# A change to a kernel

A Trainium2 kernel in raw Bass for eight cores. Each change is traced through the code before it is run; then its result is given, and at the end why.

## The inputs

From the reference program:

~~~python
D_MODEL = 2048
BATCH = 4
SEQ = 2048
DEPTH = 2
DEC_BATCH = 32
DEC_SEQ = 16
PAST_LEN = 1024
Q_BLOCK = 128
HEAD_DIM = 128
FOX_HEADS = 8
SB_HEADS = 8
FOX_WIDTH = FOX_HEADS * HEAD_DIM
SB_WIDTH = SB_HEADS * HEAD_DIM
N_AB = 4 * FOX_WIDTH + 4 * SB_WIDTH + FOX_HEADS
MLP_EXPAND = 2
C_WIDTH = MLP_EXPAND * D_MODEL
C_GROUPS = 16
C_GROUP_DIM = C_WIDTH // C_GROUPS
C_CHUNK = 128
RMS_EPS = 1e-6
LN_EPS = 1e-5
FORGET_BIAS = 2.0
ATTN_SCALE = HEAD_DIM ** -0.5
def setup_inputs(seed: int = 0) -> dict:
    key = jax.random.key(seed)
    ks = jax.random.split(key, 20)
    nrm = lambda k, shape, scale: jax.random.normal(k, shape, jnp.float32) * scale
    kv_shape = (DEC_BATCH, PAST_LEN, FOX_HEADS, HEAD_DIM)
    sb_shape = (DEC_BATCH, PAST_LEN, SB_HEADS, HEAD_DIM)
    return {
        'x_prompt': nrm(ks[0], (BATCH, SEQ, D_MODEL), 1.0),
        'x_sample': nrm(ks[1], (DEC_BATCH, DEC_SEQ, D_MODEL), 1.0),
        'cache_fox_k': nrm(ks[2], kv_shape, 1.0),
        'cache_fox_v': nrm(ks[3], kv_shape, 1.0),
        'cache_fox_logf': jax.nn.log_sigmoid(FORGET_BIAS + nrm(ks[4], (DEC_BATCH, PAST_LEN, FOX_HEADS), 1.0)),
        'cache_sb_k': nrm(ks[5], sb_shape, 1.0),
        'cache_sb_v': nrm(ks[6], sb_shape, 1.0),
        'norm0_g': 1.0 + nrm(ks[7], (D_MODEL,), 0.02),
        'w_in0': nrm(ks[8], (D_MODEL, N_AB), D_MODEL ** -0.5),
        'b_forget': FORGET_BIAS + nrm(ks[9], (FOX_HEADS,), 0.1),
        'w_out0': nrm(ks[10], (FOX_WIDTH + SB_WIDTH, D_MODEL), (FOX_WIDTH + SB_WIDTH) ** -0.5),
        'norm1_g': 1.0 + nrm(ks[11], (D_MODEL,), 0.02),
        'w_in1': nrm(ks[12], (D_MODEL, 3 * C_WIDTH), D_MODEL ** -0.5),
        'sgu_ln_g': 1.0 + nrm(ks[13], (C_WIDTH,), 0.02),
        'sgu_ln_b': nrm(ks[14], (C_WIDTH,), 0.02),
        'w_sp': nrm(ks[15], (C_GROUPS, C_CHUNK, C_CHUNK), C_CHUNK ** -0.5),
        'b_sp': 1.0 + nrm(ks[16], (C_GROUPS, C_CHUNK), 0.1),
        'w_out1': nrm(ks[17], (C_WIDTH, D_MODEL), C_WIDTH ** -0.5),
        'final_g': 1.0 + nrm(ks[18], (D_MODEL,), 0.02),
    }
~~~

## The kernel

This version passes the check below. Parts that the changes do not touch are left out, as marked.

~~~python
import numpy as np
from contextlib import ExitStack
import concourse.bass as bass
import concourse.mybir as mybir
from concourse.bass_utils import run_bass_kernel_spmd
F32 = mybir.dt.float32
BF16 = mybir.dt.bfloat16
F16 = mybir.dt.float16
AF = mybir.ActivationFunctionType
ALU = mybir.AluOpType
AX = mybir.AxisListType
D = 2048
# ... lines 13 to 17 left out
NTOK = 2112
NOWN = 1088
# ... lines 20 to 33 left out
NAT_OWN = tuple(range(8)) + (16,)
# ... lines 35 to 37 left out
PROJ += [("V", 0, i_) for i_ in range(17)] + [("Q", hh_, c_) for hh_ in range(2) for c_ in range(3)]
GATES = [("G", 0, 2), ("G", 1, 2), ("G", 0, 1), ("G", 0, 0), ("G", 1, 1), ("G", 1, 0)]
SLAB_OF = {"K": 0, "O": 0, "V": 1, "Q": 2, "G": 3}
def proj_cols(kind, i):
    if kind in "OV":
        return 256
    if kind in "QG":
        return QCH[i][1] - QCH[i][0]
    return 100 if kind == "X" else 512
def with_gates(tiles):
    total = sum(proj_cols(k, i) for k, a, i in tiles)
    out, done, gates = [], 0, list(GATES)
    for t in tiles:
        while gates and done >= 0.4 * total * (6 - len(gates)) / 6:
            out.append(gates.pop(0))
        out.append(t)
        done += proj_cols(t[0], t[2])
    return out + gates
GROUPS = [(1, 0), (1, 2), (1, 4), (1, 6), (0, 0), (0, 2), (0, 4), (0, 6)]
NSB = 4
SB_ORDER = [(512, pp) for pp in range(7, -1, -1)] + [(0, pp) for pp in range(3, -1, -1)]
FOX_ORDER = [(512, pp) for pp in range(8)] + [(0, pp) for pp in range(4)]
def steps_of(order):
    out = []
    for hh in range(2):
        for k, (base, pp) in enumerate(order):
            out.append(("p", hh, base, pp))
            if k % 6 == 5:
                out.append(("c", 2 * hh + k // 6, 0, 0))
    return out
STEPS = {1: steps_of(SB_ORDER), 0: steps_of(FOX_ORDER)}
NSTEP = 28
def step_lo(base, pp):
    return max(pp * 128, base) - base
def step_cols(st):
    return 512 - step_lo(st[2], st[3]) if st[0] == "p" else 256
TILE = []
PLAN = {}
STREAM_TILE = {}
def gate_chunks(base):
    return (1, 2) if base else (0, 1)
def new_tile(kind, g, a, i):
    TILE.append((kind, g, a, i))
    return ("tile", len(TILE) - 1)
PLAN[-1] = []
first_q_ = [("Q", hh_, c_) for hh_ in range(2) for c_ in range(3)]
for p_ in range(18):
    if p_ < 17:
        PLAN[-1].append(("N", p_))
# ... lines 87 to 89 left out
    if p_ in (5, 9):
        PLAN[-1].append(new_tile("X", 0, 0, (p_ - 5) // 4))
    PLAN[-1].append(new_tile("V", 0, 0, i_))
    if i_ in NAT_OWN:
        PLAN[-1].append(new_tile("O", 0, 0, i_))
    if i_ == 9:
        PLAN[-1].append(new_tile("X", 0, 0, 2))
    if 8 <= i_ <= 13:
        PLAN[-1].append(new_tile(*first_q_[i_ - 8][:1], 0, *first_q_[i_ - 8][1:]))
    if i_ in (13, 14):
        PLAN[-1].append(new_tile("K", 0, i_ - 13, 2))
PLAN[-1] += [("L", 0), new_tile("K", 0, 0, 3), new_tile("K", 0, 1, 3), ("L", 1)]
GATE_OF = {}
# ... lines 103 to 109 stand in the diff
    ev_ = []
    done_ = 0
    upto_ = 0
    for s_ in range(NSTEP + lag_):
        if s_ < NSTEP:
            ev_.append(("Z", s_))
        for part_ in range(2):
            upto_ += weight_[s_] / 2
            while todo_ and done_ < total_ * upto_ / sum(weight_):
                k_, a_, i_ = todo_.pop(0)
                ev_.append(new_tile(k_, g_ if k_ == "G" else g_ + 1, a_, i_))
                done_ += proj_cols(k_, i_)
                if k_ == "G":
                    GATE_OF[g_, a_, i_] = ev_[-1][1]
            if part_ == 0 and s_ + 2 < NSTEP and steps_[s_ + 2][0] == "c":
                for hh_ in range(2):
                    ev_.append(new_tile("T", g_, steps_[s_ + 2][1], hh_))
            if part_ == 0 and not m_ and s_ + 2 < NSTEP and steps_[s_ + 2][0] == "p" and steps_[s_ + 2][3] == 0:
                ev_.append(new_tile("F", g_, steps_[s_ + 2][1], steps_[s_ + 2][2]))
            if part_ == 0 and s_ == NSTEP - 1 and g_ < 7 and GROUPS[g_ + 1][0] == 0:
                ev_.append(new_tile("F", g_ + 1, 0, 512))
            if part_ == 0 and m_ and 1 <= s_ <= NSTEP:
                ev_.append(("C", s_ - 1))
            if part_ == 1 and s_ >= lag_:
                ev_.append(("V", s_ - lag_))
                k_, hh_, b_, pp_ = steps_[s_ - lag_]
                assert all((g_, h_, 2) in GATE_OF for h_ in range(2)) if k_ == "c" else (
# ... lines 137 to 142 stand in the diff
    kind, g, a, i = TILE[T]
# ... lines 144 to 150 stand in the diff
GROUP_END = {}
CACHE_TILE = {}
OUT_TILES = []
GATE_NO = {}
for T_, (k_, g_, a_, i_) in enumerate(TILE):
    if k_ == "X":
        GROUP_END[g_] = max(GROUP_END[g_], T_)
    if k_ in SLAB_OF:
        SLAB_END[4 * g_ + SLAB_OF[k_]] = T_
        if k_ != "G":
            GROUP_END[g_] = T_
    if k_ == "T":
        CACHE_TILE[4 * g_ + a_, i_] = T_
    if k_ == "O" or (k_ == "V" and i_ in NAT_OWN):
        OUT_TILES.append(T_)
    if k_ == "G":
        GATE_NO[T_] = len(GATE_NO)
PROMPT_NO = {}
# ... lines 169 to 171 left out
for g_ in range(8):
    base_g = g_ if g_ < NSB else g_ - NSB
    pn_ = 24 * base_g
    for s_, (k_, hh_, b_, pp_) in enumerate(STEPS[GROUPS[g_][0]]):
        if k_ == "p":
            PROMPT_NO[g_, s_] = pn_
            pn_ += 1
sum_, sum1_, last_ = 0, 0, None
for g_ in range(NSB):
    for s_, (k_, hh_, b_, pp_) in enumerate(STEPS[1]):
        if k_ != "p":
            continue
        PRIOR[g_, s_] = last_
        if pp_ > 0:
            sum_ += 1
            if pp_ < (7 if b_ else 3):
                sum1_ += 1
        SUM_NO[g_, s_] = sum_
        SUM1_NO[g_, s_] = sum1_
        last_ = NSTEP * g_ + s_
# ... lines 192 to 195 left out
SLAB_V1 = 32
assert all(SLAB_END[n_] < SLAB_END[n_ + 1] for n_ in range(31) if n_ % 4 != 3 and n_ > 2)
GATE_TILE = [T_ for T_ in range(len(TILE)) if TILE[T_][0] == "G"]
OUT_NO = {T_: n_ for n_, T_ in enumerate(OUT_TILES)}
STREAM_DONE = [T_ for T_ in range(len(TILE)) if TILE[T_][0] == "S"]
FROW_TILE = {(g_, a_, i_): T_ for T_, (k_, g_, a_, i_) in enumerate(TILE) if k_ == "F"}
# ... lines 202 to 207 stand in the diff
    def din(name, shape):
        return nc.dram_tensor(name, list(shape), F32, kind="ExternalInput").ap()
    def dout(name, shape):
        return nc.dram_tensor(name, list(shape), F32, kind="ExternalOutput").ap()
    xall = din("xall", [NTOK, D])
    ck = [din("cfk", [4096, 1024]), din("csk", [4096, 1024])]
# ... lines 214 to 240 left out
    with st:
        arena = st.enter_context(nc.sbuf_tensor("arena", [128, ARENA // 4], F32))
        banks = [st.enter_context(nc.psum_tensor(f"bank{i}", [128, 512], F32)) for i in range(8)]
        def sem(name):
            return st.enter_context(nc.semaphore(name))
# ... lines 246 to 258 left out
        class Region:
            def __init__(self, top, end=ARENA):
                self.top, self.end = top, end
            def take(self, shape, dt):
# ... lines 263 to 265 left out
                assert self.top <= self.end, (shape, self.top, self.end)
# ... lines 267 to 273 left out
        ones_b = cst_b[:, B_ONES, :]
# ... lines 275 to 290 left out
        mixT = main.take([128, 16, NOWN], BF16)
# ... lines 292 to 295 left out
        KT = [main.take([128, 2, NTOK], BF16) for _ in range(2)]
        mark0 = main.top
        rC = Region(mark0)
        Vg = [rC.take([128, 17, 256], BF16) for _ in range(2)]
# ... lines 300 to 307 left out
        rowg = rC.take([128, 32], F32)
        end_off = rC.top
        ubuf = [rC.take([128, 512], F32) for _ in range(2)]
        abuf = [[rC.take([128, 512], BF16) for _ in range(2)] for _ in range(2)]
        sums_off = rC.top
        spb = [[rC.take([128, 512], F16) for _ in range(2)] for _ in range(2)]
# ... lines 314 to 319 stand in the diff
            raw = Vg[1].rearrange("p a b -> p (a b)") if n == 1 else slab_raw[n % NSLAB]
            if n == 0:
                raw = mixT.rearrange("p a b -> p (a b)")[:, 6 * D:8 * D]
            return raw[:, 0:rows * ncols].rearrange("p (c n) -> p c n", c=rows)
        def wait_slab_used(pool, n):
            if n < SLAB_V1:
                pool.wait_ge(s_pt, SLAB_END[n] + 1)
# ... lines 327 to 339 left out
        def load_first_v(pool):
            src = w_in0.rearrange("(c p) n -> p c n", p=128)
            v = slab_view(1, 16, 264)
            m, h0 = GROUPS[0]
            c0 = m * 4096 + 2048 + h0 * 128
# ... lines 345 to 351 left out
        def load_group_slab(pool, n):
            g, j = divmod(n, 4)
            m, h0 = GROUPS[g]
            slab_load(pool, n, w_in0, m * 4096 + (1024, 2048, 0, 3072)[j] + h0 * 128, 256)
        s_v1 = sem("v1_tile_made")
        s_uz = sem("uz_chunk_made")
        s_pt = sem("proj_tile_made")
# ... lines 359 to 366 left out
        xt = [mixT.rearrange("p a b -> p (a b)")[:, 2 * D * k:2 * D * (k + 1)].bitcast(F32) for k in range(3)]
        xn = [KT[1].rearrange("p a b -> p (a b)")[:, k * D:(k + 1) * D] for k in range(2)]
# ... lines 369 to 440 left out
        def act_norm0(act, p):
            for k in ((0, 1) if p == 0 else (p + 1,)):
# ... lines 443 to 452 left out
                act.activation(out=r, in_=r, func=AF.Ln, scale=1.0 / D, bias=1e-6).then_inc(s_rstd, 1)
                act.wait_ge(s_rstd, 3 * k + 2)
                act.activation(out=r, in_=r, func=AF.Exp, scale=-0.5).then_inc(s_rstd, 1)
        def act_forget(act, part):
            if part == 0:
                act.wait_ge(s_lga, 17)
                for j, (r0, r1, t0, t1) in enumerate(LGP):
                    v = lg[r0:r1, t0:t1, :]
                    act.activation(out=v, in_=v, func=AF.Exp, scale=-1.0).then_inc(s_lge, 1)
                    act.wait_ge(s_lge, 2 * j + 1)
                    act.activation(out=v, in_=v, func=AF.Ln, bias=1.0).then_inc(s_lge, 1)
        def dve_norm0(dve, p):
# ... lines 465 to 468 left out
            for k in ((0, 1) if p == 0 else (p + 1,)):
# ... lines 470 to 473 left out
                dve.tensor_scalar(out=xn[k % 2][0:rows, :], in0=xt[k % 3][0:rows, :], scalar1=ssq[0:rows, k:k + 1],
                                  scalar2=None, op0=ALU.mult).then_inc(s_xn, 1)
# ... lines 476 to 479 left out
            for half in range(2):
                pv3 = bank_bf(3 + (p % 2) * 2 + half).rearrange("p (a b) -> p a b", a=8)
                dve.wait_ge(s_tp, 2 * p + half + 1)
                dve.tensor_tensor(out=hT[:, half * 8:(half + 1) * 8, t0:t0 + rows], in0=pv3[:, :, 0:rows],
                                  in1=gT[:, half * 8:(half + 1) * 8].unsqueeze(2).to_broadcast([128, 8, rows]),
                                  op=ALU.mult).then_inc(s_hT, 1)
        def dve_forget(dve, part):
            if part == 0:
                for j, (r0, r1, t0, t1) in enumerate(LGP):
                    dve.wait_ge(s_lge, 2 * j + 2)
                    dve.tensor_scalar(out=logf[r0:r1, t0:t1, :], in0=lg[r0:r1, t0:t1, :], scalar1=-1.0, scalar2=None,
                                      op0=ALU.mult).then_inc(s_lf, 1)
                dve.wait_ge(s_lf, 2)
                dve.tensor_tensor(out=pair, in0=logf[:, 0:8, :], in1=logf[:, 8:16, :], op=ALU.add).then_inc(s_sp0, 1)
                dve.memset(Spre[:, 0, :], 0.0).then_inc(s_sp0, 1)
                for pp in range(7):
                    dve.wait_ge(s_sp0, 2 + pp)
                    dve.tensor_tensor(out=Spre[:, pp + 1, :], in0=Spre[:, pp, :], in1=pair[:, pp, :],
                                      op=ALU.add).then_inc(s_sp0, 1)
                dve.memset(csuf[:, 7, :], 0.0).then_inc(s_csuf, 1)
                dve.wait_ge(s_clf, 64)
                for t in range(6, -1, -1):
                    dve.wait_ge(s_csuf, 7 - t)
                    dve.tensor_tensor(out=csuf[:, t, :], in0=csuf[:, t + 1, :], in1=clfT[:, t + 1, :], op=ALU.add).then_inc(s_csuf, 1)
# ... lines 504 to 507 left out
            dve.tensor_scalar(out=Fneg, in0=banks[7][:, 0:128].rearrange("p (a b) -> p a b", a=16), scalar1=-1.0,
                              scalar2=None, op0=ALU.mult).then_inc(s_F2, 1)
            dve.wait_ge(s_pG, 1)
            dve.tensor_copy(out=Gsuf, in_=banks[3][:, 0:256].rearrange("p (t n) -> p t n", t=8))
            dve.tensor_scalar(out=Gnew[0:64, :], in0=banks[3][0:64, 256:264], scalar1=-1.0, scalar2=None, op0=ALU.mult
# ... lines 513 to 553 left out
        s_ea = sem("tile_kept_act")
# ... lines 555 to 561 left out
        s_S = sem("sb_running_sum_made")
        s_S1 = sem("sb_running_sum_begun")
        s_c = sem("sb_suffix_summed")
        s_a = sem("sb_weights_made")
        s_v = sem("sb_values_added")
        s_so = sem("sb_out_gated")
        f_z = sem("fox_scores_made")
# ... lines 569 to 575 stand in the diff
        f_gs = sem("fox_stream_out_gated")
        def wait_bank(pe, T):
            if T >= 3:
                if DVE_EV[T - 3]:
                    pe.wait_ge(s_ed, DVE_EV[T - 3])
                if ACT_EV[T - 3]:
                    pe.wait_ge(s_ea, ACT_EV[T - 3])
        def pe_tile(pe, T):
            kind, g, hh, i = TILE[T]
            bk = banks[T % 3]
            wait_bank(pe, T)
            if kind == "T":
# ... lines 588 to 591 left out
                                       identity=ident_b)
                ins.then_inc(s_pt, 1)
                return
            if kind == "F":
                h = GROUPS[g][1] + hh
                for k in range(4):
# ... lines 598 to 603 stand in the diff
                for h in range(2):
                    for k in range(4 if i < 2 else 1):
                        rows, c0 = (128, (4 * h + k) * 128) if i < 2 else (64, h * 64)
                        ins = pe.transpose(out=bank_bf(T % 3)[:, c0:c0 + rows], in_=Knb[k][0:rows, h * 128:(h + 1) * 128],
                                           identity=ident_b[0:rows, 0:rows])
                ins.then_inc(s_pt, 1)
# ... lines 610 to 614 left out
            for c in range(16):
                slab_wait(pe, n, c)
                if kind in "KQG":
                    c0, c1 = KCH[i] if kind == "K" else QCH[i]
                    ins = pe.matmul(out=bk[:, 0:c1 - c0], lhsT=w[:, c, hh * 128:(hh + 1) * 128], rhs=hT[:, c, c0:c1],
                                    start=(c == 0), stop=(c == 15))
                else:
                    rows = tile_rows(i)
                    t0 = tok_col(i)
                    if g == 0 and c == 0:
                        pe.wait_ge(s_hT, 2 * NORM_POS[i] + 2)
                    ins = pe.matmul(out=bk[0:rows, 0:264 if n == 1 else 256], lhsT=hT[:, c, t0:t0 + rows],
                                    rhs=w[:, c, :], start=(c == 0), stop=(c == 15))
# ... lines 628 to 633 stand in the diff
            hg = GROUPS[g][0] * 8 + GROUPS[g][1]
            dve.wait_ge(s_pt, T + 1)
            if kind == "K":
                dve.tensor_copy(out=KT[g % 2][:, hh, i * 512:i * 512 + 512], in_=bk[:, :]).then_inc(s_ed, 1)
            elif kind == "V":
                rows = tile_rows(i)
                if g == 0:
                    dve.tensor_tensor(out=lg[0:rows, i, :], in0=bk[0:rows, 256:264], in1=bfB[0:rows, :], op=ALU.add
                                      ).then_inc(s_lga, 1)
                dve.tensor_copy(out=Vg[g % 2][0:rows, i, :], in_=bk[0:rows, 0:256]).then_inc(s_ed, 1)
            elif kind == "O":
                rows = tile_rows(i)
                dve.tensor_copy(out=Knb[i % 4][0:rows, :], in_=bk[0:rows, 0:256]).then_inc(s_ed, 1)
            elif kind == "X" and i < 2:
                dve.tensor_copy(out=KT[g % 2][:, :, i * 512:i * 512 + 512],
                                in_=bank_bf(T % 3).rearrange("p (h n) -> p h n", h=2)).then_inc(s_ed, 1)
            elif kind == "X":
                dve.tensor_copy(out=KT[g % 2][:, :, 2048:2112],
                                in_=bank_bf(T % 3)[:, 0:128].rearrange("p (h n) -> p h n", h=2)).then_inc(s_ed, 1)
            elif kind == "Q":
                c0, c1 = QCH[i]
                dve.tensor_scalar(out=QT[g % 2][:, hh, c0:c1], in0=bk[:, 0:c1 - c0], scalar1=SCALE, scalar2=None, op0=ALU.mult
                                  ).then_inc(s_ed, 1)
            elif kind == "G":
                c0, c1 = QCH[i]
                dve.wait_ge(s_gs, 3 * GATE_NO[T] + 3)
                dve.tensor_tensor(out=mixT[:, hg + hh, c0:c1], in0=bk[:, 0:c1 - c0], in1=gtmp[:, 0:c1 - c0], op=ALU.mult
                                  ).then_inc(s_ed, 1)
            elif kind == "F":
                k = fox_half(g, hh, i)
                if k == 1:
                    dve.wait_ge(s_S, SUM_TOTAL)
                    dve.wait_ge(s_c, 2 * NSTEP * NSB)
                elif k >= 2:
                    dve.wait_ge(f_t, 2 * FOX_END[k - 2] + 2)
                dve.tensor_copy(out=Frow[k % 2], in_=bk[:, :]).then_inc(s_ed, 1)
# ... lines 670 to 673 left out
        def wait_gates(dve, g, heads, chunks):
            dve.wait_ge(s_ed, max(DVE_EV[GATE_OF[g, hh, c]] for hh in heads for c in chunks))
        def act_tile(act, T):
            kind, g, hh, i = TILE[T]
            bk = banks[T % 3]
            if kind == "G":
                n = QCH[i][1] - QCH[i][0]
                k = 3 * GATE_NO[T]
                act.wait_ge(s_pt, T + 1)
                if k:
                    act.wait_ge(s_ed, DVE_EV[GATE_TILE[GATE_NO[T] - 1]])
                act.activation(out=gtmp[:, 0:n], in_=bk[:, 0:n], func=AF.Exp, scale=-1.0).then_inc(s_gs, 1)
                act.wait_ge(s_gs, k + 1)
# ... lines 687 to 692 stand in the diff
                    wait_stream_done(act, 4 * g + hh - 1)
                act.activation(out=KcT[:, 1, :], in_=bank_bf(T % 3), func=AF.Copy).then_inc(s_ea, 1)
            elif T in OUT_NO:
                n = OUT_NO[T]
                rows = tile_rows(i)
                act.wait_ge(s_pt, T + 1)
# ... lines 699 to 701 left out
                act.activation(out=stg[n % 3][0:rows, :], in_=bk[0:rows, 0:256], func=AF.Copy).then_inc(s_ea, 1)
        def sp_tile(sp, T):
            kind, g, hh, i = TILE[T]
            if T in OUT_NO:
                n = OUT_NO[T]
                rows = tile_rows(i)
                m, h0 = GROUPS[g]
                name = out_names[m][kind == "V"]
                dst = okv[name][i * 128:(i + 1) * 128, :] if i < 8 else okv[name + "_s"]
                sp.wait_ge(s_ea, ACT_EV[T])
                sp.dma_start(out=dst[:, h0 * 128:h0 * 128 + 256], in_=stg[n % 3][0:rows, :]).then_inc(s_stg[n % 3], 16)
        def wait_stream_done(eng, j):
            eng.wait_ge(s_pt, STREAM_DONE[j] + 1)
        def load_cache_k(pool, j):
            g, b = divmod(j, 4)
            m, h0 = GROUPS[g]
            if j:
                pool.wait_ge(s_pt, CACHE_TILE[j - 1, 1] + 1)
            pool.dma_start(out=Kc, in_=ck[m][b * 1024:(b + 1) * 1024, h0 * 128:h0 * 128 + 256].rearrange("(t p) n -> p t n", p=128)
                           ).then_inc(s_kc, 16)
        def load_cache_v(pool, j):
            g, b = divmod(j, 4)
            m, h0 = GROUPS[g]
            if j:
                wait_stream_done(pool, j - 1)
            pool.dma_start(out=Vc, in_=cv[m][b * 1024:(b + 1) * 1024, h0 * 128:h0 * 128 + 256].rearrange("(t p) n -> p t n", p=128)
                           ).then_inc(s_vc, 16)
        def pool_tile(pool, T):
            kind, g, hh, i = TILE[T]
# ... lines 731 to 750 left out
        def wait_values(eng, g, s):
            if STEPS[GROUPS[g][0]][s][0] == "c":
                eng.wait_ge(s_pt, STREAM_TILE[g, s] + 1)
            else:
                eng.wait_ge(s_v if g < NSB else f_v, PROMPT_NO[g, s] + 1)
        def pe_stream_values(pe, g, s, sums):
# ... lines 757 to 774 left out
            ins.then_inc(s_pt, 1)
        def pe_stream_scores(pe, g, b, o0, o1, masks, s_done):
            pe.wait_ge(s_ed, DVE_EV[CACHE_TILE[4 * g + b, 0]])
            pe.wait_ge(s_ea, ACT_EV[CACHE_TILE[4 * g + b, 1]])
# ... lines 779 to 795 left out
        def pe_scores_sb(pe, g, s):
# ... lines 797 to 809 left out
            lo = step_lo(base, pp)
            diag = pp * 128 >= base
            for z in range(2):
                kb = 8 * z + pp
# ... lines 814 to 819 left out
        def act_scores_sb(act, g, s):
# ... lines 821 to 823 left out
            lo, hi, nr = (step_lo(base, pp), 512, 128) if kind == "p" else (0, 256, 64)
# ... lines 825 to 829 left out
            for z, (rows, cs) in enumerate(parts):
# ... lines 831 to 833 left out
                act.activation(out=ubuf[z][0:rows, cs], in_=o[z][0:rows, cs], func=AF.Exp).then_inc(s_e, 1)
            if n >= 2:
                act.wait_ge(s_c, 2 * (n - 1))
                g2, s2 = divmod(n - 2, NSTEP)
                if (g2, s2) in SUM_NO and SUM_NO[g2, s2]:
                    act.wait_ge(s_S, SUM_NO[g2, s2])
            for z, (rows, cs) in enumerate(parts):
                act.wait_ge(s_e, 2 * n + z + 1)
                act.activation(out=spb[n % 2][z][0:rows, cs], in_=ubuf[z][0:rows, cs], func=AF.Ln, bias=1.0).then_inc(s_sp, 1)
        def pool_sum_sb(pool, g, s):
# ... lines 844 to 849 left out
            lo = step_lo(base, pp)
# ... lines 851 to 854 left out
            if SUM_NO[g, s] > 1:
                pool.wait_ge(s_S, SUM_NO[g, s] - 1)
            if k == 0:
                pool.tensor_tensor(out=new[:, lo:512], in0=spb[n % 2][0][:, lo:512], in1=spb[n % 2][1][:, lo:512], op=ALU.add
                                   ).then_inc(s_S, 1)
# ... lines 860 to 864 left out
            pool.tensor_tensor(out=new[:, lo1:512], in0=new[:, lo1:512], in1=Srun[k % 2][:, lo1:512], op=ALU.add
                               ).then_inc(s_S, 1)
        def pe_suffix_sb(pe, g, s):
# ... lines 868 to 881 left out
            lo = step_lo(base, pp)
# ... lines 883 to 885 left out
            if pp < first:
                lo1 = step_lo(base, pp + 1)
                pe.wait_ge(s_S, SUM_NO[divmod(PRIOR[g, s], NSTEP)])
# ... lines 889 to 893 left out
        def act_weights_sb(act, g, s):
# ... lines 895 to 897 left out
            lo = step_lo(base, pp) if kind == "p" else 0
            parts = ((128, slice(lo, 512)), (128, slice(lo, 512))) if kind == "p" else ((128, slice(0, 256)), (64, slice(0, 32)))
            if n >= 2:
                wait_values(act, *divmod(n - 2, NSTEP))
            for z, (rows, cs) in enumerate(parts):
                act.wait_ge(s_c, 2 * n + z + 1)
                act.activation(out=abuf[n % 2][z][0:rows, cs], in_=o[z][0:rows, cs], func=AF.Exp).then_inc(s_a, 1)
        def pe_values_sb(pe, g, s):
# ... lines 906 to 911 left out
            lo = step_lo(base, pp)
            half_no = 4 * g + 2 * hh + (base == 0)
            if pp == (7 if base else 3):
                if half_no:
                    pe.wait_ge(s_so, half_no)
            for z in range(2):
                kb = 8 * z + pp
# ... lines 919 to 923 left out
        def dve_values_sb(dve, g, s):
            kind, hh, base, pp = STEPS[1][s]
            hg = 8 + GROUPS[g][1]
            if kind == "c":
# ... lines 928 to 931 left out
                dve.wait_ge(s_pt, T + 1)
                dve.tensor_tensor(out=out, in0=banks[T % 3][:, 0:32].rearrange("p (h q) -> p h q", h=2), in1=out, op=ALU.mult
                                  ).then_inc(s_ed, 1)
            elif pp == 0:
                out = mixT[:, hg + hh, base:base + 512]
                wait_gates(dve, g, (hh,), gate_chunks(base))
                dve.wait_ge(s_v, PROMPT_NO[g, s] + 1)
                dve.tensor_tensor(out=out, in0=banks[7][:, :], in1=out, op=ALU.mult).then_inc(s_so, 1)
        def fox_banks(g, s):
            n = 2 * (NSTEP * (g - NSB) + s)
            return banks[3 + n % 3], banks[3 + (n + 1) % 3]
        def pe_scores_fox(pe, g, s):
            kind, hh, base, pp = STEPS[0][s]
            n = NSTEP * (g - NSB) + s
            o = fox_banks(g, s)
            if s == 0:
                pe.wait_ge(s_ed, DVE_EV[GROUP_END[g]])
                if g == NSB:
                    pe.wait_ge(s_a, 2 * NSTEP * NSB)
# ... lines 951 to 955 left out
            lo = step_lo(base, pp)
            diag = pp * 128 >= base
            for z in range(2):
                kb = 8 * z + pp
                if 2 * n + z >= 3:
                    pe.wait_ge(f_t, 2 * n + z - 2)
                ins = pe.matmul(out=o[z][:, lo:512], lhsT=KT[g % 2][:, hh, kb * 128:(kb + 1) * 128],
                                rhs=QT[g % 2][:, hh, base + lo:base + 512], start=True, stop=not diag)
                if diag:
                    ins = pe.matmul(out=o[z][:, lo:lo + 128], lhsT=ident_b, rhs=not_other_first(pp) if z else cst_b[:, B_NLE, :],
                                    start=False, stop=True)
                ins.then_inc(f_z, 1)
        def dve_scores_fox(dve, g, s):
            kind, hh, base, pp = STEPS[0][s]
            m, h0 = GROUPS[g]
            n = NSTEP * (g - NSB) + s
            o = fox_banks(g, s)
            if g == NSB and s == 0:
                dve.wait_ge(s_sp, 2 * NSTEP * NSB)
            for z in range(2):
                dve.wait_ge(f_z, 2 * n + z + 1)
                if n:
                    dve.wait_ge(f_p, 2 * (n - 1) + z + 1)
                if kind == "p":
                    lo = step_lo(base, pp)
                    if pp == 0 and z == 0:
                        dve.wait_ge(s_ed, DVE_EV[FROW_TILE[g, hh, base]])
                    dve.tensor_tensor(out=ubuf[z][:, lo:512], in0=o[z][:, lo:512],
                                      in1=Frow[fox_half(g, hh, base) % 2][:, lo:512], op=ALU.subtract).then_inc(f_t, 1)
                elif z == 0:
                    b = hh
                    dve.tensor_tensor(out=ubuf[0][:, 0:256].rearrange("p (t h q) -> p t h q", t=8, h=2),
                                      in0=o[0][:, 0:256].rearrange("p (t h q) -> p t h q", t=8, h=2),
                                      in1=Gsuf[:, :, b * 8 + h0:b * 8 + h0 + 2].unsqueeze(3).to_broadcast([128, 8, 2, 16]), op=ALU.add
                                      ).then_inc(f_t, 1)
                else:
                    dve.tensor_tensor(out=ubuf[1][0:64, 0:32].rearrange("p (h q) -> p h q", h=2),
                                      in0=o[1][0:64, 0:32].rearrange("p (h q) -> p h q", h=2),
                                      in1=Gnew[0:64, h0:h0 + 2].unsqueeze(2).to_broadcast([64, 2, 16]), op=ALU.add
                                      ).then_inc(f_t, 1)
        def act_scores_fox(act, g, s):
            kind, hh, base, pp = STEPS[0][s]
# ... lines 998 to 1004 stand in the diff
                    lo = step_lo(base, pp)
                    kb = 8 * z + pp
                    act.activation(out=abuf[s % 2][z][:, lo:512], in_=ubuf[z][:, lo:512], func=AF.Exp,
                                   bias=Fneg[:, kb, h0 + hh:h0 + hh + 1], scale=1.0).then_inc(f_p, 1)
                else:
                    rows, nc_ = (64, 32) if z else (128, 256)
                    act.activation(out=abuf[s % 2][z][0:rows, 0:nc_], in_=ubuf[z][0:rows, 0:nc_], func=AF.Exp).then_inc(f_p, 1)
        def fox_half(g, hh, base):
            return 4 * (g - NSB) + 2 * hh + (base == 0)
        def pe_values_fox(pe, g, s):
            kind, hh, base, pp = STEPS[0][s]
            n = NSTEP * (g - NSB) + s
            if kind == "c":
                pe.wait_ge(f_p, 2 * n + 2)
                pe_stream_values(pe, g, s, True)
# ... lines 1020 to 1039 stand in the diff
                T = STREAM_TILE[g, s]
                j = 4 * (g - NSB) + TILE[T][2]
                act.wait_ge(s_pt, T + 1)
                if j:
                    act.wait_ge(s_ed, DVE_EV[STREAM_DONE[4 * NSB + j - 1]])
# ... lines 1045 to 1060 stand in the diff
            if kind == "c":
                T = STREAM_TILE[g, s]
                b = TILE[T][2]
                j = 4 * (g - NSB) + b
                wait_gates(dve, g, (0, 1), (2,))
                dve.wait_ge(s_pt, T + 1)
                dve.wait_ge(f_rs, 2 * j + 2)
                if j:
                    dve.wait_ge(f_gs, j)
                dve.tensor_tensor(out=rowg, in0=banks[T % 3][:, 0:32], in1=rowf, op=ALU.mult).then_inc(s_ed, 1)
# ... lines 1071 to 1086 stand in the diff
                if what == "tile":
                    pe_tile(pe, x)
                elif what == "N":
                    pe_norm0(pe, x)
                elif what == "L":
                    pe_forget(pe, x)
                elif what == "Z" and sb:
                    pe_scores_sb(pe, g, x)
                elif what == "Z":
                    pe_scores_fox(pe, g, x)
                elif what == "C":
# ... lines 1098 to 1102 left out
        def act_window(act, g):
            sb = g >= 0 and g < NSB
            for what, x in PLAN[g]:
                if what == "tile":
                    act_tile(act, x)
                elif what == "N":
                    act_norm0(act, x)
                elif what == "L":
                    act_forget(act, x)
                elif what == "Z" and sb:
                    act_scores_sb(act, g, x)
                elif what == "Z":
                    act_scores_fox(act, g, x)
                elif what == "C":
                    act_weights_sb(act, g, x)
                elif not sb:
                    act_values_fox(act, g, x)
        def dve_window(dve, g):
            sb = g >= 0 and g < NSB
            for what, x in PLAN[g]:
                if what == "tile":
                    dve_tile(dve, x)
                elif what == "N":
                    dve_norm0(dve, x)
                elif what == "L":
                    dve_forget(dve, x)
                elif what == "Z" and not sb:
                    dve_scores_fox(dve, g, x)
                elif what == "V" and sb:
                    dve_values_sb(dve, g, x)
                elif what == "V":
                    dve_values_fox(dve, g, x)
        def pool_window(pool, g):
            for what, x in PLAN[g]:
                if what == "tile":
# ... lines 1138 to 1145 stand in the diff
            for what, x in PLAN[g]:
                if what == "tile":
                    sp_tile(sp, x)
                elif what == "N":
                    sp_norm0(sp, x)
                elif what == "L":
# ... lines 1152 to 1158 left out
        hpb += [KT[k].rearrange("p a b -> p (a b)").bitcast(F32)[:, 0:D] for k in range(2)]
# ... lines 1160 to 1170 left out
        OUT0_NO = {iq: t for t, iq in enumerate(OUT0_SEQ)}
# ... lines 1172 to 1176 left out
        def load_w_out0(pool, a, j):
            pool.wait_ge(s_pt, SLAB_END[31 if a else 29] + 1)
# ... lines 1179 to 1235 left out
        def act_out0(act):
            for i in range(9):
# ... lines 1238 to 1245 left out
                act.activation(out=r, in_=r, func=AF.Ln, scale=1.0 / D, bias=1e-6).then_inc(s_rstd1, 1)
                act.wait_ge(s_rstd1, 3 * i + 2)
                act.activation(out=r, in_=r, func=AF.Exp, scale=-0.5).then_inc(s_rstd1, 1)
        def dve_out0(dve):
            def normalise(i):
                rows = own_rows(i)
                dve.wait_ge(s_rstd1, 3 * i + 3)
                dve.tensor_scalar(out=xn5[i % 2][0:rows, :], in0=hpb[HP_BUF[i]][0:rows, :], scalar1=ssq5[0:rows, i:i + 1],
                                  scalar2=None, op0=ALU.mult).then_inc(s_xn1, 1)
            def keep(i):
                rows = own_rows(i)
                for half_ in range(2):
                    pv3 = bank_bf((i % 2) * 2 + half_).rearrange("p (a b) -> p a b", a=8)
                    dve.wait_ge(s_tp1, 2 * i + half_ + 1)
                    dve.tensor_tensor(out=h1T[:, half_ * 8:(half_ + 1) * 8, i * 128:i * 128 + rows], in0=pv3[:, :, 0:rows],
                                      in1=gT[:, 16 + half_ * 8:16 + (half_ + 1) * 8].unsqueeze(2).to_broadcast([128, 8, rows]),
                                      op=ALU.mult).then_inc(s_h1, 1)
# ... lines 1263 to 1285 left out
        s1, s2, rstd1, nmr1 = (rS.take([128, 9], F32) for _ in range(4))
# ... lines 1287 to 1375 left out
        def pool_layer1(pool):
# ... lines 1377 to 1380 left out
            for i in range(9):
                rows = own_rows(i)
                pool.wait_ge(s_nm, i + 1)
                pool.tensor_scalar(out=vb[0:rows, LN_DVE:32, i, :], in0=vb[0:rows, LN_DVE:32, i, :], scalar1=rstd1[0:rows, i:i + 1],
                                   scalar2=nmr1[0:rows, i:i + 1], op0=ALU.mult, op1=ALU.add).then_inc(s_vp, 1)
            for n in range(2, 4):
                load_uz(pool, n)
            for c in range(32):
                pool.wait_ge(s_up, 3 * (c + 1))
                pool.wait_ge(s_zs, 3 * (c + 1))
                pool.tensor_tensor(out=gT_view(c), in0=tprod, in1=szb, op=ALU.mult).then_inc(s_gt, 1)
# ... lines 1392 to 1398 left out
        def pe_v1_tile(pe, k, i):
# ... lines 1400 to 1403 left out
            bk = banks[V1_BANKS[t % 6]]
# ... lines 1405 to 1478 left out
        def act_layer1(act):
            def rstd_of(i):
# ... lines 1481 to 1483 left out
                act.activation(out=r, in_=s2[0:rows, i:i + 1], func=AF.Ln, bias=1e-5).then_inc(s_la, 1)
                act.wait_ge(s_la, 2 * i + 1)
                act.activation(out=r, in_=r, func=AF.Exp, scale=-0.5).then_inc(s_la, 1)
            act.wait_ge(s_hs[2], 16)
            act.wait_ge(s_hs[3], 16)
            for t, (k, i) in enumerate(V1_SEQ):
                sv = 15 - k
                rows = own_rows(i)
                bk = banks[V1_BANKS[t % 6]]
# ... lines 1493 to 1502 left out
            for c in range(32):
# ... lines 1504 to 1506 left out
                for bk, (t0, t1) in zip((2, 3, 7), QCH):
                    act.activation(out=szb[:, t0:t1], in_=banks[bk][:, 0:t1 - t0], func=AF.Silu).then_inc(s_zs, 1)
        def dve_layer1(dve):
# ... lines 1510 to 1514 left out
            def moments(i):
# ... lines 1516 to 1521 left out
                dve.tensor_scalar(out=m, in0=m, scalar1=1.0 / 4096, scalar2=None, op0=ALU.mult).then_inc(s_ln, 1)
                dve.wait_ge(s_ln, 5 * i + 3)
                dve.tensor_tensor(out=n, in0=m, in1=m, op=ALU.mult).then_inc(s_ln, 1)
                dve.wait_ge(s_ln, 5 * i + 4)
                dve.scalar_tensor_tensor(out=q, in0=q, scalar=1.0 / 4096, in1=n, op0=ALU.mult, op1=ALU.subtract).then_inc(s_ln, 1)
            def apply(i):
# ... lines 1528 to 1533 left out
                dve.tensor_scalar(out=vb[0:rows, 0:LN_DVE, i, :], in0=vb[0:rows, 0:LN_DVE, i, :], scalar1=r, scalar2=n, op0=ALU.mult,
                                  op1=ALU.add).then_inc(s_vn, 1)
            wait_hp_stored(dve)
            for k in range(14):
# ... lines 1538 to 1541 left out
                elif k == 3:
                    for hf in range(2):
                        dve.wait_ge(s_wt, hf + 1)
                        dve.tensor_tensor(out=WspT[:, hf * 8:(hf + 1) * 8, :], in0=bank_bf(hf).rearrange("p (g t) -> p g t", g=8),
                                          in1=MLE_b.unsqueeze(1).to_broadcast([128, 8, 128]), op=ALU.mult).then_inc(s_wk, 1)
# ... lines 1547 to 1572 left out
            for c in range(32):
# ... lines 1574 to 1576 left out
                dve.scalar_tensor_tensor(out=bias2, in0=RSW[:, g, :], scalar=betT[:, c:c + 1], in1=bspB[:, g, :], op0=ALU.mult,
                                         op1=ALU.add).then_inc(s_b2, 1)
# ... lines 1579 to 1597 left out
                if c < 8:
                    cs = slice(c * 512, (c + 1) * 512)
                    dve.tensor_scalar(out=vsf[0:64, cs], in0=vsf[0:64, cs], scalar1=rstd1[0:64, 8:9], scalar2=nmr1[0:64, 8:9],
                                      op0=ALU.mult, op1=ALU.add).then_inc(s_vg, 1)
                    dve.wait_ge(s_vg, 3 * c + 1)
                    dve.wait_ge(s_gb, 32 * (c + 1))
                    dve.tensor_tensor(out=vsf[0:64, cs], in0=vsf[0:64, cs], in1=gb[:, 0:512], op=ALU.mult).then_inc(s_vg, 1)
                    dve.wait_ge(s_vg, 3 * c + 2)
                    dve.tensor_tensor(out=vsf[0:64, cs], in0=vsf[0:64, cs], in1=gb[:, 512:1024], op=ALU.add).then_inc(s_vg, 1)
# ... lines 1607 to 1680 left out
        def dve_out1(dve):
# ... lines 1682 to 1685 left out
            def scale(i):
                rows = own_rows(i)
                dve.wait_ge(s_l7, 2 * i + 2)
                dve.scalar_tensor_tensor(out=hpF[i][0:rows, :], in0=hpF[i][0:rows, :], scalar=tot7[0:rows, i:i + 1],
                                         in1=gfB[0:rows, :], op0=ALU.mult, op1=ALU.mult).then_inc(s_y, 1)
            for j in range(6):
                c0, n = out1_cols(j)
                for i in range(9):
# ... lines 1694 to 1700 left out
                    dve.tensor_tensor(out=hpF[i][0:rows, c0:c0 + n], in0=banks[OUT1_BANKS[t % 8]][0:rows, 0:n],
                                      in1=hpF[i][0:rows, c0:c0 + n], op=ALU.add).then_inc(s_a7, 1)
# ... lines 1703 to 1722 left out
        def act_rstd2(act, i):
# ... lines 1724 to 1726 left out
            act.activation(out=r, in_=r, func=AF.Ln, scale=1.0 / D, bias=1e-6).then_inc(s_l7, 1)
            act.wait_ge(s_l7, 2 * i + 1)
            act.activation(out=r, in_=r, func=AF.Exp, scale=-0.5).then_inc(s_l7, 1)
# ... lines 1730 to 1792 left out
def kernel(x_prompt, x_sample, cache_fox_k, cache_fox_v, cache_fox_logf, cache_sb_k, cache_sb_v,
# ... lines 1794 to 1821 left out
    R = res.results
# ... lines 1823 to 1845 left out
~~~

## The check

Each version is built for the chip and then run in the instruction-level simulator with its race detector on. The run must end, and the outputs must be finite and agree with the reference within bounds. A version can fail by a data race, a semaphore race, a deadlock, NaN or inf, wrong values, a read of memory that it has not written, or a refusal by the build. The simulator fills memory that was never written with NaN and refuses most reads of bytes that still belong to an earlier tile. The race detector takes semaphore waits and drains, with what follows from them, as order. Queue order serves between TensorE's matmuls and transposes, except in the row-tile case below; on another engine it does not order a compute instruction's write after an earlier compute instruction's read, whatever the distance. It also counts as data races, when nothing orders them, two engines on one PSUM bank and 32-partition quadrant, reads included; two matmuls from different row tiles of one tiling mode into one bank and quadrant; and two Pool instructions in which different Q7 cores both read or both write the same 16 partitions, the cores being counted from each operand's start partition. A wait on an engine's compute instruction covers its earlier compute instructions. Most reads of SBUF or PSUM bytes last written under another tensor's name are refused, padding included.

## Change 1, to the kernel above

~~~diff
--- before.py
+++ after.py
@@ -103,7 +103,7 @@
 for g_ in range(8):
     m_ = GROUPS[g_][0]
     steps_ = STEPS[m_]
-    lag_ = 2 if m_ else 1
+    lag_ = 2
     weight_ = [step_cols(st_) + 256 for st_ in steps_] + [256] * lag_
     todo_ = with_gates(PROJ if g_ < 7 else [])
     total_ = sum(proj_cols(t_[0], t_[2]) for t_ in todo_) * (1 if g_ < 7 else 2.5)
@@ -137,6 +137,9 @@
                     pp_ != (0 if m_ else 7 if b_ else 3) or all((g_, hh_, c_) in GATE_OF for c_ in gate_chunks(b_)))
                 if steps_[s_ - lag_][0] == "c":
                     STREAM_TILE[g_, s_ - lag_] = new_tile("S", g_, steps_[s_ - lag_][1], 0)[1]
+                k_, hh_, b_, pp_ = steps_[s_ - lag_ - 1] if s_ > lag_ else ("c", 0, 0, 0)
+                if not m_ and k_ == "p" and pp_ == (7 if b_ else 3):
+                    ev_.append(new_tile("R", g_, hh_, b_))
     assert not todo_
     PLAN[g_] = ev_
 def on_dve(T):
@@ -144,7 +147,7 @@
     return kind in "KVQGSFXO" or (kind == "T" and i == 0)
 def on_act(T):
     kind, g, a, i = TILE[T]
-    return kind == "O" or (kind == "V" and i in NAT_OWN) or (kind == "T" and i == 1)
+    return kind in "OR" or (kind == "V" and i in NAT_OWN) or (kind == "T" and i == 1)
 DVE_EV = np.cumsum([on_dve(T) for T in range(len(TILE))]).tolist()
 ACT_EV = np.cumsum([on_act(T) for T in range(len(TILE))]).tolist()
 SLAB_END = {}
@@ -202,6 +205,19 @@
 SUM_TOTAL = sum_
 FOX_END = {4 * (g_ - NSB) + 2 * hh_ + (b_ == 0): NSTEP * (g_ - NSB) + s_ for g_ in range(NSB, 8)
            for s_, (k_, hh_, b_, pp_) in enumerate(STEPS[0]) if k_ == "p" and pp_ == (7 if b_ else 3)}
+FOX_ADDED = {}
+FOX_SUMMED = []
+ROW_TILE = []
+f_ = 0
+for g_ in range(NSB, 8):
+    for s_, (k_, hh_, b_, pp_) in enumerate(STEPS[0]):
+        if k_ == "p":
+            f_ += 2 if pp_ else 1
+        FOX_ADDED[g_, s_] = f_
+        if k_ == "p" and pp_ == (7 if b_ else 3):
+            f_ += 2
+            FOX_SUMMED.append(f_)
+            ROW_TILE += [T_ for T_, t_ in enumerate(TILE) if t_ == ("R", g_, hh_, b_)]
 KEY_TILE = {(g_, i_): T_ for T_, (k_, g_, a_, i_) in enumerate(TILE) if k_ == "O"}
 def build_program():
     nc = bass.Bass("TRN2", target_bir_lowering=False)
@@ -314,6 +330,10 @@
         Srun = [rC.take([128, 512], F16) for _ in range(2)]
         recip = view_at(sums_off, [128, 512], F32)
         quot = view_at(sums_off + 2048, [128, 512], F32)
+        wsum = {g: (mixT[:, 6:8, :] if g < 7 else KT[0]).rearrange("p a b -> p (a b)")[:, 0:2048] for g in range(NSB, 8)}
+        wsum_f = {g: wsum[g][:, 0:1024].bitcast(F32) for g in wsum}
+        wsum_hi = {g: wsum[g][:, 1024:1536] for g in wsum}
+        wsum_lo = {g: wsum[g][:, 1536:2048] for g in wsum}
         Frow = [rC.take([128, 512], F32), view_at(sums_off + 4096, [128, 512], F32)]
         s_slab = [[sem(f"slab{i}_{q}_landed") for q in range(4)] for i in range(NSLAB)]
         def slab_view(n, rows, ncols):
@@ -569,7 +589,8 @@
         f_t = sem("fox_exponents_made")
         f_p = sem("fox_weights_made")
         f_v = sem("fox_values_added")
-        f_r = sem("fox_sums_act_steps")
+        f_s = sem("fox_row_sum_steps")
+        f_r = sem("fox_sums_inverted")
         f_o = sem("fox_out_divided")
         f_g = sem("fox_out_gated")
         f_rs = sem("fox_stream_sums_act_steps")
@@ -598,6 +619,11 @@
                     ins = pe.matmul(out=bk[:, k * 128:(k + 1) * 128],
                                     lhsT=Fneg[:, i // 128 + k, h:h + 1].to_broadcast([128, 128]), rhs=ident_f, start=True, stop=True)
                 ins.then_inc(s_pt, 1)
+                return
+            if kind == "R":
+                pe.wait_ge(f_s, FOX_SUMMED[fox_half(g, hh, i)])
+                pe.matmul(out=bk[:, :], lhsT=ones_b, rhs=wsum_hi[g], start=True, stop=False)
+                pe.matmul(out=bk[:, :], lhsT=ones_b, rhs=wsum_lo[g], start=False, stop=True).then_inc(s_pt, 1)
                 return
             if kind == "X":
                 pe.wait_ge(s_ed, DVE_EV[KEY_TILE[g, (3, 7, 16)[i]]])
@@ -628,6 +654,16 @@
             ins.then_inc(s_pt, 1)
         def dve_tile(dve, T):
             kind, g, hh, i = TILE[T]
+            if kind == "R":
+                k = fox_half(g, hh, i)
+                dve.wait_ge(f_r, k + 1)
+                if k:
+                    dve.wait_ge(f_g, k)
+                dve.tensor_tensor(out=quot, in0=banks[6 + k % 2][:, :], in1=recip, op=ALU.mult).then_inc(f_o, 1)
+                out = mixT[:, GROUPS[g][1] + hh, i:i + 512]
+                wait_gates(dve, g, (hh,), gate_chunks(i))
+                dve.wait_ge(f_o, k + 1)
+                dve.tensor_tensor(out=out, in0=quot, in1=out, op=ALU.mult).then_inc(f_g, 1)
             if not on_dve(T):
                 return
             bk = banks[T % 3]
@@ -687,6 +723,16 @@
                 act.activation(out=gtmp[:, 0:n], in_=gtmp[:, 0:n], func=AF.Ln, bias=1.0).then_inc(s_gs, 1)
                 act.wait_ge(s_gs, k + 2)
                 act.activation(out=gtmp[:, 0:n], in_=gtmp[:, 0:n], func=AF.Exp, scale=-1.0).then_inc(s_gs, 1)
+            elif kind == "R":
+                k = fox_half(g, hh, i)
+                act.wait_ge(s_pt, T + 1)
+                if k:
+                    act.wait_ge(f_o, k)
+                else:
+                    act.wait_ge(s_S, SUM_TOTAL)
+                act.activation(out=recip, in_=bk[:, :], func=AF.Ln).then_inc(s_ea, 1)
+                act.wait_ge(s_ea, ACT_EV[T])
+                act.activation(out=recip, in_=recip, func=AF.Exp, scale=-1.0).then_inc(f_r, 1)
             elif kind == "T" and i == 1:
                 act.wait_ge(s_pt, T + 1)
                 if 4 * g + hh:
@@ -998,7 +1044,10 @@
             m, h0 = GROUPS[g]
             n = NSTEP * (g - NSB) + s
             if NSTEP * g + s >= 2:
-                wait_values(act, *divmod(NSTEP * g + s - 2, NSTEP))
+                g2, s2 = divmod(NSTEP * g + s - 2, NSTEP)
+                wait_values(act, g2, s2)
+                if g2 >= NSB:
+                    act.wait_ge(f_s, FOX_ADDED[g2, s2])
             for z in range(2):
                 act.wait_ge(f_t, 2 * n + z + 1)
                 if kind == "p":
@@ -1020,20 +1069,44 @@
                 return
             lo = step_lo(base, pp)
             half_no = fox_half(g, hh, base)
-            if pp == 0:
-                if half_no:
-                    pe.wait_ge(f_o, half_no)
-                else:
-                    pe.wait_ge(s_so, 4 * NSB)
+            if pp == 0 and half_no == 1:
+                pe.wait_ge(s_so, 4 * NSB)
+            elif pp == 0 and half_no:
+                pe.wait_ge(f_o, half_no - 1)
             end = pp == (7 if base else 3)
             for z in range(2):
                 kb = 8 * z + pp
                 pe.wait_ge(f_p, 2 * n + z + 1)
-                pe.matmul(out=banks[7][:, lo:512], lhsT=Vg[g % 2][:, kb, hh * 128:(hh + 1) * 128], rhs=abuf[s % 2][z][:, lo:512],
-                          start=(pp == 0 and z == 0), stop=(end and z == 1))
-                ins = pe.matmul(out=banks[6][:, lo:512], lhsT=ones_b, rhs=abuf[s % 2][z][:, lo:512],
-                                start=(pp == 0 and z == 0), stop=(end and z == 1))
+                ins = pe.matmul(out=banks[6 + half_no % 2][:, lo:512], lhsT=Vg[g % 2][:, kb, hh * 128:(hh + 1) * 128],
+                                rhs=abuf[s % 2][z][:, lo:512], start=(pp == 0 and z == 0), stop=(end and z == 1))
             ins.then_inc(f_v, 1)
+        def pool_sum_fox(pool, g, s):
+            kind, hh, base, pp = STEPS[0][s]
+            if kind == "c":
+                return
+            n = NSTEP * (g - NSB) + s
+            lo = step_lo(base, pp)
+            acc = wsum_f[g]
+            p0, p1 = abuf[s % 2]
+            upto = FOX_ADDED[g, s]
+            pool.wait_ge(f_p, 2 * n + 2)
+            if pp == 0:
+                if upto > 1:
+                    pool.wait_ge(f_s, upto - 1)
+                pool.tensor_tensor(out=acc, in0=p0, in1=p1, op=ALU.add).then_inc(f_s, 1)
+            else:
+                pool.wait_ge(f_s, upto - 2)
+                pool.tensor_tensor(out=acc[:, lo:512], in0=acc[:, lo:512], in1=p0[:, lo:512], op=ALU.add).then_inc(f_s, 1)
+                pool.wait_ge(f_s, upto - 1)
+                pool.tensor_tensor(out=acc[:, lo:512], in0=acc[:, lo:512], in1=p1[:, lo:512], op=ALU.add).then_inc(f_s, 1)
+            if pp == (7 if base else 3):
+                k = fox_half(g, hh, base)
+                if k:
+                    pool.wait_ge(s_pt, ROW_TILE[k - 1] + 1)
+                pool.wait_ge(f_s, upto)
+                pool.tensor_copy(out=wsum_hi[g], in_=acc).then_inc(f_s, 1)
+                pool.wait_ge(f_s, upto + 1)
+                pool.tensor_tensor(out=wsum_lo[g], in0=acc, in1=wsum_hi[g], op=ALU.subtract).then_inc(f_s, 1)
         def act_values_fox(act, g, s):
             kind, hh, base, pp = STEPS[0][s]
             if kind == "c":
@@ -1045,16 +1118,6 @@
                 act.activation(out=rowf, in_=banks[T % 3][:, 64:96], func=AF.Ln).then_inc(f_rs, 1)
                 act.wait_ge(f_rs, 2 * j + 1)
                 act.activation(out=rowf, in_=rowf, func=AF.Exp, scale=-1.0).then_inc(f_rs, 1)
-            elif pp == (7 if base else 3):
-                k = fox_half(g, hh, base)
-                act.wait_ge(f_v, PROMPT_NO[g, s] + 1)
-                if k:
-                    act.wait_ge(f_o, k)
-                else:
-                    act.wait_ge(s_S, SUM_TOTAL)
-                act.activation(out=recip, in_=banks[6][:, :], func=AF.Ln).then_inc(f_r, 1)
-                act.wait_ge(f_r, 2 * k + 1)
-                act.activation(out=recip, in_=recip, func=AF.Exp, scale=-1.0).then_inc(f_r, 1)
         def dve_values_fox(dve, g, s):
             kind, hh, base, pp = STEPS[0][s]
             m, h0 = GROUPS[g]
@@ -1071,16 +1134,6 @@
                 out = mixT[:, h0:h0 + 2, 1024 + 16 * b:1040 + 16 * b]
                 dve.wait_ge(s_ed, DVE_EV[T])
                 dve.tensor_tensor(out=out, in0=rowg.rearrange("p (h q) -> p h q", h=2), in1=out, op=ALU.mult).then_inc(f_gs, 1)
-            elif pp == (7 if base else 3):
-                k = fox_half(g, hh, base)
-                dve.wait_ge(f_r, 2 * k + 2)
-                if k:
-                    dve.wait_ge(f_g, k)
-                dve.tensor_tensor(out=quot, in0=banks[7][:, :], in1=recip, op=ALU.mult).then_inc(f_o, 1)
-                out = mixT[:, h0 + hh, base:base + 512]
-                wait_gates(dve, g, (hh,), gate_chunks(base))
-                dve.wait_ge(f_o, k + 1)
-                dve.tensor_tensor(out=out, in0=quot, in1=out, op=ALU.mult).then_inc(f_g, 1)
         def pe_window(pe, g):
             sb = g >= 0 and g < NSB
             for what, x in PLAN[g]:
@@ -1138,8 +1191,10 @@
                     pool_tile(pool, x)
                 elif what == "N":
                     pool_norm0(pool, x)
-                elif what == "Z" and g < NSB:
+                elif what == "Z" and 0 <= g < NSB:
                     pool_sum_sb(pool, g, x)
+                elif what == "Z":
+                    pool_sum_fox(pool, g, x)
                 elif what == "V" and STEPS[GROUPS[g][0]][x][0] == "c":
                     pool_stream(pool, 4 * g + STEPS[GROUPS[g][0]][x][1])
         def sp_window(sp, g):
~~~

### Trace

1. Hunks, in order.
   - Plan: `lag_` becomes 2 for fox groups. A new tile kind "R" goes one event after the V event of the last step of a half.
   - `on_act` counts "R", so `ACT_EV` and s_ea grow.
   - New tables: `FOX_ADDED` and `FOX_SUMMED` count f_s, `ROW_TILE` lists the R tiles.
   - `wsum` views: mixT rows 6:8 for groups 4 to 6, KT[0] for group 7. They split into 512 fp32 and two runs of 512 bf16.
   - Semaphores: f_s is new, and f_r now counts one per half.
   - `pe_tile` R: two ones-matmuls into banks[T % 3]. `dve_tile` R: quot and gating. `act_tile` R: Ln and Exp into recip.
   - `act_scores_fox`: an added wait on f_s.
   - `pe_values_fox`: values alternate between banks 6 and 7, and the sum matmul is gone. `pool_sum_fox` is new.
   - `act_values_fox` and `dve_values_fox` lose their end-of-half branches. `pool_window` calls the new function at Z.

2. f_s counts. Half 0 covers steps 0 to 5, 7 and 8. pp=0 gives 1 and seven further steps give 2 each, so `FOX_ADDED[4,8]` is 15, and hi and lo bring it to 17. Step 9 (pp=0) has upto 18 and waits for 17, so every earlier Pool compute instruction has finished. Step 1 has upto 3 and waits for 1, then 2. At step 8 the copy waits for 15 and the subtract for 16. `FOX_SUMMED[0]` is 17. The counts match.

3. Do the wsum bytes belong to someone else? Groups 4 to 6 write mixT rows 0 to 5, so rows 6:8 are unused until group 7's G tiles. The last R of group 6 comes from step 26, at `s_` = 29, and is the last tile of PLAN[6]. In it DVE waits `f_r, k + 1`, which follows PE's reads and Pool's writes, before DVE reaches any group 7 gate. For group 7, Pool's first write waits on f_p, which follows f_t and f_z and therefore PE's earlier reads of KT[0]. The later loads into KT through `hpb` are left out and are not judged.

4. Operands. Pool touches SBUF only, and the Trainium skill's PSUM page bars only PSUM operands there. R's accumulation pair opens with `start=True` on hi and continues with lo in the same bank, as the PSUM rules for an accumulation group ask. Two 2176-column halves hold the 2048-column view, so the shapes fit.

5. Banks 6 and 7. Half 0 writes bank 6 without a wait of its own, but `pe.wait_ge(s_a, 2 * NSTEP * NSB)` at group 4's first score covers ACT's reads of the suffix sums. Half 1 waits for s_so 16 on bank 7. Half 2 waits for f_o at least 1, which is half 0's quot read; half 3 waits for 2. No conflict shows.

6. Removed branches took along ACT's f_v wait, the f_o and s_S waits, and DVE's f_r and f_g waits. The R branches restore them: ACT waits `s_pt, T + 1`, where R follows the value matmuls on PE (the TensorE page states that matmuls complete in program order). `f_o, k` protects recip, and `f_g, k` protects quot.

7. What does `lag_ = 2` do to ACT's unchanged wait? `act_scores_fox` at step s calls `wait_values` for step s-2 before anything else. Formerly V(s-1) stood in event s, so V(s-2) stood in event s-1. Now V(s-2) stands at the end of event s itself, after that event's projection tiles. ACT therefore stands at Z s, unable to evacuate event s's tiles, until PE passes them all and does V(s-2). For a "c" step this wait is `s_pt, STREAM_TILE[g, s] + 1`.

8. Can PE pass them? Tiles use banks[T % 3], and `wait_bank` asks for T-3's ACT_EV as well as its DVE_EV. The fourth tile within one event needs the first evacuated. If that first tile is an ACT tile, PE and ACT wait for each other. The question is whether any event holds such a sequence.

9. Count one event exactly. The destinations of a group need 9 O tiles (2304), 3 X (300), 4 K (2048), 17 V (4352) and 6 Q (2176), which is 11180. The O, X and K order is left out, but the printed line appends V and then Q after them. The gates add 2176, giving `total_` = 13356. The last gate's threshold is 0.4 × 11180 × 5/6 = 3727, below 4652, so all six gates precede V. Hence V0 starts at done = 4652 + 2176 = 6828 whatever the order before it. V1 starts at 7084, V2 at 7340, V3 at 7596, V4 at 7852.

10. Weights: per head, prompt columns 3328 + 1280, cache steps 512, plus 14 × 256, make 8704. Two heads and the lag's 512 give 17920. The rate is 13356 / 17920 = 0.7453125. Step 13 is the cache step "c" (k = 11), so its S tile is made in event `s_` = 15.

11. Event 15, for group 4. `upto_` before it is 8704 + 768 = 9472, threshold 7059.6: V1 at 7084 was not taken in event 14. Part 0: `upto_` 9856, threshold 7345.8: V1 (7084) and V2 (7340) are taken. Part 1: 10240, threshold 7632: V3 (7596) is taken and V4 is not. Step 17 is neither "c" nor pp 0, so no T or F tile appears. The next `new_tile` is S for step 13. With S numbered T, V1 is T-3.

12. Follow the cycle. V1 is in `NAT_OWN`, so `on_act` is true, and ACT copies it to stg in the event after Z 15. ACT at Z 15 waits for s_pt to reach S's number plus one. PE can count S only after writing banks[T % 3], the bank still holding V1. The opening lines of `pe_stream_values` are left out, but `wait_bank` is the rule for that bank, and with it PE waits for s_ea = ACT_EV[V1], which ACT cannot give. S → V1's ACT copy → Z 15 → S closes. Without a wait there, the matmul would instead overwrite that bank before ACT's read of it.

13. Is there another route for ACT? Each engine walks PLAN in order, and ACT's Z call precedes the tile call. Before the change S of step 13 was in event 14, ahead of Z 15, so the pattern was harmless. SB groups also use lag 2, but they wait for values inside C(s-1), two steps back, that is V(s-3), already in the preceding event. The fox path has no such delay.

14. Event 4 and event 11 also add two T tiles, and may lock earlier, depending on the hidden order. They can only move the same fault forward.

15. Weighing: the sums, banks and recycled buffers hold on the printed lines. The cycle in event 15 is fixed by the plan and independent of timing. The forecast is that the run stops in group 4, with ACT waiting for the stream tile and PE for ACT's copy of V1.

Verdict before the run: it deadlocks (chance of passing: 6 in 100).

### Result

The version deadlocked.

~~~text
DeadlockException: Deadlock detected!
simulate(): machine quiescent with 5 timeline(s) still parked — deadlock:
  Core 0: ACT waits for PE, PE waits for ACT.
  Core 0: ACT is stuck at I-25364 (EventSemaphore, just before kernel.py:1056): proj_tile_made (Sem114) is 302 and must be >= 303. PE I-8639 (Matmult, kernel.py:820) would add 1, but comes 28 instructions after I-8611, where PE is stuck; 185 more instructions would add to it.
  Core 0: PE is stuck at I-8611 (EventSemaphore, just before kernel.py:811): tile_kept_act (Sem140) is 119 and must be >= 120. ACT I-25373 (Activation, kernel.py:748) would add 1, but comes 9 instructions after I-25364, where ACT is stuck; 72 more instructions would add to it.
  Core 0: PL is stuck at I-31247 (EventSemaphore, just before kernel.py:1099): fox_weights_made (Sem158) is 30 and must be >= 32. ACT I-25367 (Activation, kernel.py:1056) would add 1, but comes 3 instructions after I-25364, where ACT is stuck; 193 more instructions would add to it.
  Core 0: DVE is stuck at I-28429 (EventSemaphore, just before kernel.py:1133): proj_tile_made (Sem114) is 302 and must be >= 303. PE I-8639 (Matmult, kernel.py:820) would add 1, but comes 28 instructions after I-8611, where PE is stuck; 185 more instructions would add to it.
  Core 0: SP is stuck at I-32447 (EventSemaphore, just before kernel.py:758): tile_kept_act (Sem140) is 119 and must be >= 120. ACT I-25373 (Activation, kernel.py:748) would add 1, but comes 9 instructions after I-25364, where ACT is stuck; 72 more instructions would add to it.
~~~

## Trying a fix

Step 12 found it: ACT at Z 15 (`fox_weights_made` 30 of Pool's 32) needs S as `proj_tile_made` 303, while PE needs V1's copy, `tile_kept_act` 120. A repair must put fox V(s-2) between Z s and event s's tiles, in every engine's order, keeping lag 2.

~~~diff
--- before.py
+++ after.py
@@ -114,6 +114,6 @@
         if s_ < NSTEP:
             ev_.append(("Z", s_))
-        for part_ in range(2):
-            upto_ += weight_[s_] / 2
+        for part_ in (0, 1) if m_ else (2, 0, 1):
+            upto_ += weight_[s_] / 2 if part_ < 2 else 0
             while todo_ and done_ < total_ * upto_ / sum(weight_):
                 k_, a_, i_ = todo_.pop(0)
@@ -131,5 +131,5 @@
             if part_ == 0 and m_ and 1 <= s_ <= NSTEP:
                 ev_.append(("C", s_ - 1))
-            if part_ == 1 and s_ >= lag_:
+            if part_ == (1 if m_ else 2) and s_ >= lag_:
                 ev_.append(("V", s_ - lag_))
                 k_, hh_, b_, pp_ = steps_[s_ - lag_]
~~~

PE now reaches V(s-2), and S with it, having passed only tiles of earlier events, which ACT evacuates before Z s. The extra part adds no weight, so it takes no projection tile; the gate asserts still hold, in group 7 too. R follows V in the same event, and Pool's sums lie three steps back. The hidden risk is the left-out load into KT[0] through `hpb`, which may not wait for group 7's sums. A pass is somewhat likelier than not. Chance of passing: 66 in 100.

The patched version passed the check.

The run confirms that PE and ACT no longer lock and that the `hpb` loads, which the forecast flagged from left-out lines, pass as well; the patched version was not run on a chip. The patch cures the fault and keeps `lag_` at 2. It gives up change 1's placement: event s's projection tiles no longer stand between Z s and V(s-2) on PE. The word "must" in the try is too strong: this order is one repair, and any order that lets ACT copy V1 out before it waits for S would also break this cycle.

## Why change 1 failed

The rule that decides the case is that an in-order engine must not wait for an event that another engine reaches only after the waiting engine's own later work. Here the cycle comes from PE's wait for the bank's last evacuation and from the order in which every engine walks `PLAN`. Formerly `lag_` was 1 for fox groups, so V(s-2) stood in the event before Z s.

A chip would hang too (not run): the cycle is in the code, and the Trainium skill's hang page lists unsatisfiable semaphore waits as a cause.

The trace in hindsight. Steps 11 and 12 decided the case, and they hold.

Step 4 is false in "Two 2176-column halves": `mixT[:, 6:8, :]` is two rows of 1088, together 2176 elements, which still hold 2048; `KT[0]` has 4224.

Step 12 rested on left-out opening lines of `pe_stream_values`; PE's stall on `tile_kept_act` settles that a wait stands there. Step 3 left the later `hpb` loads unjudged; the patched version's pass clears them as far as the simulator checks. Step 14's doubt about events 4 and 11 is settled: neither locked earlier.

To carry over. When a plan change delays a consumer event, recheck each engine's waits for it: an engine that waits for it ahead of its own tile evacuations in the same event can lock with PE on the rotating banks.
